# Reworked final normalisation and output stage: gain folded into the last projection's epilogue, one chunk moved to GpSimd, output DMAs reordered

A Trainium2 kernel in Tile, reviewed for correctness before it was run.

## The reference

~~~python
import jax, jax.numpy as jnp
from jax import lax
import numpy as np
import math
import jax
import jax.numpy as jnp
D_MODEL = 1024
BATCH = 1
SEQ = 512
DEPTH = 1
LRU_WIDTH = D_MODEL * 5 // 4
LRU_HEADS = 10
LRU_HEAD_DIM = LRU_WIDTH // LRU_HEADS
LRU_C = 8.0
LRU_CONV = 4
POOL_WIDTH = D_MODEL
POOL_WINDOWS = (2, 4, 8, 16)
POOL_GROUPS = len(POOL_WINDOWS)
POOL_GROUP_DIM = POOL_WIDTH // POOL_GROUPS
N_BRANCHES = 2
IN_WIDTH = LRU_WIDTH + POOL_WIDTH + N_BRANCHES * D_MODEL
D_FF = D_MODEL * 11 // 4
FFN_CONV = 3
RMS_EPS = 1e-6
def rms_norm(x, g):
    x32 = x.astype(jnp.float32)
    y = x32 * lax.rsqrt(jnp.mean(x32 * x32, axis=-1, keepdims=True) + RMS_EPS)
    return (y * g.astype(jnp.float32)).astype(x.dtype)
def depthwise_conv(x, w, b, left):
    k_width = w.shape[0]
    s = x.shape[1]
    xp = jnp.pad(x, ((0, 0), (left, k_width - 1 - left), (0, 0)))
    y = b
    for k in range(k_width):
        y = y + w[k] * xp[:, k:k + s]
    return y
def block_diag(x, w, b):
    bsz, s, _ = x.shape
    h, i, j = w.shape
    y = jnp.einsum('bshi,hij->bshj', x.reshape(bsz, s, h, i), w)
    return y.reshape(bsz, s, h * j) + b
def _lin_combine(left, right):
    a_l, b_l = left
    a_r, b_r = right
    return a_l * a_r, a_r * b_l + b_r
def rglru_direction(xc, wa, ba, wx, bx, lam, reverse):
    x32 = xc.astype(jnp.float32)
    r = jax.nn.sigmoid(block_diag(xc, wa, ba).astype(jnp.float32))
    i = jax.nn.sigmoid(block_diag(xc, wx, bx).astype(jnp.float32))
    log_a = -LRU_C * r * jax.nn.softplus(-lam.astype(jnp.float32))
    a = jnp.exp(log_a)
    b_in = jnp.sqrt(-jnp.expm1(2.0 * log_a)) * (i * x32)
    _, h = lax.associative_scan(_lin_combine, (a, b_in), axis=1, reverse=reverse)
    return h
def multiscale_pool(u):
    bsz, s, width = u.shape
    u32 = u.astype(jnp.float32)
    csum = jnp.concatenate([jnp.zeros((bsz, 1, width), jnp.float32),
                            jnp.cumsum(u32, axis=1)], axis=1)
    t = jnp.arange(s)
    outs = []
    for g, w in enumerate(POOL_WINDOWS):
        sl = slice(g * POOL_GROUP_DIM, (g + 1) * POOL_GROUP_DIM)
        cg = csum[..., sl]
        lo = jnp.clip(t - w // 2, 0, s - 1)
        hi = jnp.clip(t + w // 2 - 1, 0, s - 1)
        win_sum = jnp.take(cg, hi + 1, axis=1) - jnp.take(cg, lo, axis=1)
        count = (hi - lo + 1).astype(jnp.float32)[None, :, None]
        outs.append(win_sum / count - u32[..., sl])
    return jnp.concatenate(outs, axis=-1).astype(u.dtype)
def first_inputs(seed: int = 0) -> dict:
    key = jax.random.key(seed)
    ks = jax.random.split(key, 32)
    f32 = jnp.float32
    L = DEPTH
    def nrm(k, shape, scale):
        return jax.random.normal(k, shape, f32) * scale
    def gain(k, shape):
        return 1.0 + 0.05 * jax.random.normal(k, shape, f32)
    def lru_lambda(k):
        u = jax.random.uniform(k, (L, LRU_WIDTH), f32, 0.9, 0.999)
        s = u ** (1.0 / LRU_C)
        return jnp.log(s) - jnp.log1p(-s)
    return {
        "x": jax.random.normal(ks[0], (BATCH, SEQ, D_MODEL), f32),
        "g_mix": gain(ks[1], (L, D_MODEL)),
        "w_in": nrm(ks[2], (L, D_MODEL, IN_WIDTH), D_MODEL ** -0.5),
        "b_gate": nrm(ks[3], (L, N_BRANCHES * D_MODEL), 0.01),
        "conv_a_w": nrm(ks[4], (L, LRU_CONV, LRU_WIDTH), LRU_CONV ** -0.5),
        "conv_a_b": nrm(ks[5], (L, LRU_WIDTH), 0.01),
        "wa_f": nrm(ks[6], (L, LRU_HEADS, LRU_HEAD_DIM, LRU_HEAD_DIM), LRU_HEAD_DIM ** -0.5),
        "ba_f": nrm(ks[7], (L, LRU_WIDTH), 0.01),
        "wx_f": nrm(ks[8], (L, LRU_HEADS, LRU_HEAD_DIM, LRU_HEAD_DIM), LRU_HEAD_DIM ** -0.5),
        "bx_f": nrm(ks[9], (L, LRU_WIDTH), 0.01),
        "lam_f": lru_lambda(ks[10]),
        "wa_b": nrm(ks[11], (L, LRU_HEADS, LRU_HEAD_DIM, LRU_HEAD_DIM), LRU_HEAD_DIM ** -0.5),
        "ba_b": nrm(ks[12], (L, LRU_WIDTH), 0.01),
        "wx_b": nrm(ks[13], (L, LRU_HEADS, LRU_HEAD_DIM, LRU_HEAD_DIM), LRU_HEAD_DIM ** -0.5),
        "bx_b": nrm(ks[14], (L, LRU_WIDTH), 0.01),
        "lam_b": lru_lambda(ks[15]),
        "w_pool": nrm(ks[16], (L, POOL_GROUPS, POOL_GROUP_DIM, POOL_GROUP_DIM), POOL_GROUP_DIM ** -0.5),
        "b_pool": nrm(ks[17], (L, POOL_WIDTH), 0.01),
        "pool_scale": gain(ks[18], (L, POOL_WIDTH)),
        "p_a": nrm(ks[19], (L, LRU_WIDTH, D_MODEL), LRU_WIDTH ** -0.5),
        "p_b": nrm(ks[20], (L, POOL_WIDTH, D_MODEL), POOL_WIDTH ** -0.5),
        "w_out": nrm(ks[21], (L, D_MODEL, D_MODEL), D_MODEL ** -0.5),
        "g_ffn": gain(ks[22], (L, D_MODEL)),
        "w_up": nrm(ks[23], (L, D_MODEL, 2 * D_FF), D_MODEL ** -0.5),
        "conv_f_w": nrm(ks[24], (L, FFN_CONV, 2 * D_FF), FFN_CONV ** -0.5),
        "conv_f_b": nrm(ks[25], (L, 2 * D_FF), 0.01),
        "w_down": nrm(ks[26], (L, D_FF, D_MODEL), D_FF ** -0.5),
        "g_final": gain(ks[27], (D_MODEL,)),
    }
def first_block(x, g_mix, w_in, b_gate, conv_a_w, conv_a_b, wa_f, ba_f, wx_f, bx_f, lam_f,
              wa_b, ba_b, wx_b, bx_b, lam_b, w_pool, b_pool, pool_scale, p_a, p_b, w_out,
              g_ffn, w_up, conv_f_w, conv_f_b, w_down, g_final):
    for l in range(DEPTH):
        h = rms_norm(x, g_mix[l])
        proj = h @ w_in[l]
        u_a = proj[..., :LRU_WIDTH]
        u_b = proj[..., LRU_WIDTH:LRU_WIDTH + POOL_WIDTH]
        gate_logits = proj[..., LRU_WIDTH + POOL_WIDTH:] + b_gate[l]
        xa = depthwise_conv(u_a, conv_a_w[l], conv_a_b[l], LRU_CONV // 2)
        h_fwd = rglru_direction(xa, wa_f[l], ba_f[l], wx_f[l], bx_f[l], lam_f[l], False)
        h_bwd = rglru_direction(xa, wa_b[l], ba_b[l], wx_b[l], bx_b[l], lam_b[l], True)
        y_a = (h_fwd + h_bwd).astype(x.dtype) @ p_a[l]
        pooled = multiscale_pool(u_b)
        y_b = (block_diag(pooled, w_pool[l], b_pool[l]) * pool_scale[l]) @ p_b[l]
        gates = jax.nn.sigmoid(gate_logits.astype(jnp.float32)).astype(x.dtype)
        merged = gates[..., :D_MODEL] * y_a + gates[..., D_MODEL:] * y_b
        x = x + merged @ w_out[l]
        h = rms_norm(x, g_ffn[l])
        up = depthwise_conv(h @ w_up[l], conv_f_w[l], conv_f_b[l], FFN_CONV // 2)
        act = jax.nn.gelu(up[..., :D_FF], approximate=True) * up[..., D_FF:]
        x = x + act @ w_down[l]
    return rms_norm(x, g_final)
SSM_WIDTH = 512
SSM_GROUP = 16
SSM_GROUPS = SSM_WIDTH // SSM_GROUP
SSM_STATE = 64
ATT_HEADS = 8
ATT_HEAD_DIM = 64
ATT_WIDTH = ATT_HEADS * ATT_HEAD_DIM
KV_LATENT = 128
IDX_HEADS = 4
IDX_HEAD_DIM = 64
TOPK_MAX = 256
Q_BLOCK = 128
FFN_HIDDEN = ((-(-8 * D_MODEL // 3) + 255) // 256) * 256
IN_SIZES = (SSM_WIDTH, ATT_WIDTH, KV_LATENT, IDX_HEADS * IDX_HEAD_DIM, IDX_HEAD_DIM, IDX_HEADS, D_MODEL, D_MODEL)
D_IN = sum(IN_SIZES)
EPS = 1e-6
def rms_norm_2(x, g):
    xf = x.astype(jnp.float32)
    y = xf * lax.rsqrt(jnp.mean(xf * xf, axis=-1, keepdims=True) + EPS)
    return (y * g.astype(jnp.float32)).astype(x.dtype)
def split_cols(z, sizes):
    offs = []
    o = 0
    for s in sizes[:-1]:
        o += s
        offs.append(o)
    return jnp.split(z, offs, axis=-1)
def s5_branch(xs, a_re, a_im, log_dt, b_re, b_im, c_re, c_im, d_skip, w_glu, b_glu):
    bsz, seq, _ = xs.shape
    xg = xs.reshape(bsz, seq, SSM_GROUPS, SSM_GROUP)
    dt = jnp.exp(log_dt)[:, None]
    mag = jnp.exp(a_re * dt)
    ang = a_im * dt
    lb_re = mag * jnp.cos(ang)
    lb_im = mag * jnp.sin(ang)
    den = a_re * a_re + a_im * a_im
    coef_re = ((lb_re - 1.0) * a_re + lb_im * a_im) / den
    coef_im = (lb_im * a_re - (lb_re - 1.0) * a_im) / den
    bb_re = coef_re[..., None] * b_re - coef_im[..., None] * b_im
    bb_im = coef_re[..., None] * b_im + coef_im[..., None] * b_re
    bu_re = jnp.einsum('blgc,gpc->blgp', xg, bb_re)
    bu_im = jnp.einsum('blgc,gpc->blgp', xg, bb_im)
    ar = jnp.broadcast_to(lb_re, bu_re.shape)
    ai = jnp.broadcast_to(lb_im, bu_im.shape)
    def combine(e1, e2):
        a1r, a1i, b1r, b1i = e1
        a2r, a2i, b2r, b2i = e2
        nar = a1r * a2r - a1i * a2i
        nai = a1r * a2i + a1i * a2r
        nbr = a2r * b1r - a2i * b1i + b2r
        nbi = a2r * b1i + a2i * b1r + b2i
        return (nar, nai, nbr, nbi)
    _, _, s_re, s_im = lax.associative_scan(combine, (ar, ai, bu_re, bu_im), axis=1)
    y = jnp.einsum('blgp,gcp->blgc', s_re, c_re) - jnp.einsum('blgp,gcp->blgc', s_im, c_im)
    y = y.reshape(bsz, seq, SSM_WIDTH) + d_skip * xs
    y = jax.nn.gelu(y)
    z = y @ w_glu + b_glu
    val, gate = jnp.split(z, 2, axis=-1)
    return val * jax.nn.sigmoid(gate)
def dsa_branch(q, c_kv, q_idx, k_idx, w_idx, w_uk, w_uv):
    bsz, seq = q.shape[0], q.shape[1]
    topk = min(TOPK_MAX, seq // 4)
    nblk = seq // Q_BLOCK
    q_lat = jnp.einsum('blhd,chd->blhc', q, w_uk) * (ATT_HEAD_DIM ** -0.5)
    w_idx = w_idx * (IDX_HEADS ** -0.5)
    q_idx = q_idx * (IDX_HEAD_DIM ** -0.5)
    def to_blocks(t):
        return jnp.moveaxis(t.reshape((bsz, nblk, Q_BLOCK) + t.shape[2:]), 1, 0)
    key_pos = jnp.arange(seq)
    def one_block(args):
        blk, ql, qi, wi = args
        q_pos = blk * Q_BLOCK + jnp.arange(Q_BLOCK)
        rel = jax.nn.relu(jnp.einsum('bqhd,bkd->bqhk', qi, k_idx).astype(jnp.float32))
        iscore = jnp.einsum('bqhk,bqh->bqk', rel, wi.astype(jnp.float32))
        causal = key_pos[None, :] <= q_pos[:, None]
        iscore = jnp.where(causal[None], iscore, -jnp.inf)
        _, sel = lax.top_k(iscore, topk)
        valid = sel <= q_pos[None, :, None]
        c_sel = jax.vmap(lambda cb, ib: cb[ib])(c_kv, sel)
        logits = jnp.einsum('bqhc,bqkc->bhqk', ql, c_sel).astype(jnp.float32)
        logits = jnp.where(valid[:, None], logits, -jnp.inf)
        p = jax.nn.softmax(logits, axis=-1).astype(c_sel.dtype)
        return jnp.einsum('bhqk,bqkc->bqhc', p, c_sel)
    o = lax.map(one_block, (jnp.arange(nblk), to_blocks(q_lat), to_blocks(q_idx), to_blocks(w_idx)))
    o = jnp.moveaxis(o, 0, 1).reshape(bsz, seq, ATT_HEADS, KV_LATENT)
    out = jnp.einsum('blhc,chd->blhd', o, w_uv)
    return out.reshape(bsz, seq, ATT_WIDTH)
def second_inputs(seed: int = 0) -> dict:
    key = jax.random.key(seed)
    ks = jax.random.split(key, 27)
    f32 = jnp.float32
    def nrm(k, shape, s):
        return jax.random.normal(k, shape, f32) * s
    def gain(k, shape):
        return 1.0 + 0.05 * jax.random.normal(k, shape, f32)
    G, P, Cg = SSM_GROUPS, SSM_STATE, SSM_GROUP
    a_im0 = jnp.broadcast_to(jnp.pi * jnp.arange(P, dtype=f32), (DEPTH, G, P))
    return {
        'x': nrm(ks[0], (BATCH, SEQ, D_MODEL), 1.0),
        'c': nrm(ks[1], (BATCH, D_MODEL), 1.0),
        'w_mod': nrm(ks[2], (DEPTH, D_MODEL, 6 * D_MODEL), 0.5 * D_MODEL ** -0.5),
        'b_mod': nrm(ks[3], (DEPTH, 6 * D_MODEL), 0.01),
        'norm1_g': gain(ks[4], (DEPTH, D_MODEL)),
        'w_in': nrm(ks[5], (DEPTH, D_MODEL, D_IN), D_MODEL ** -0.5),
        'ssm_a_re': -0.5 + nrm(ks[6], (DEPTH, G, P), 0.01),
        'ssm_a_im': a_im0 + nrm(ks[7], (DEPTH, G, P), 0.01),
        'ssm_log_dt': jax.random.uniform(ks[8], (DEPTH, G), f32, math.log(1e-3), math.log(1e-1)),
        'ssm_b_re': nrm(ks[9], (DEPTH, G, P, Cg), (2 * Cg) ** -0.5),
        'ssm_b_im': nrm(ks[10], (DEPTH, G, P, Cg), (2 * Cg) ** -0.5),
        'ssm_c_re': nrm(ks[11], (DEPTH, G, Cg, P), (2 * P) ** -0.5),
        'ssm_c_im': nrm(ks[12], (DEPTH, G, Cg, P), (2 * P) ** -0.5),
        'ssm_d': nrm(ks[13], (DEPTH, SSM_WIDTH), 1.0),
        'w_ssm_glu': nrm(ks[14], (DEPTH, SSM_WIDTH, 2 * D_MODEL), SSM_WIDTH ** -0.5),
        'b_ssm_glu': nrm(ks[15], (DEPTH, 2 * D_MODEL), 0.01),
        'kv_norm_g': gain(ks[16], (DEPTH, KV_LATENT)),
        'idx_k_norm_g': gain(ks[17], (DEPTH, IDX_HEAD_DIM)),
        'w_uk': nrm(ks[18], (DEPTH, KV_LATENT, ATT_HEADS, ATT_HEAD_DIM), KV_LATENT ** -0.5),
        'w_uv': nrm(ks[19], (DEPTH, KV_LATENT, ATT_HEADS, ATT_HEAD_DIM), KV_LATENT ** -0.5),
        'w_attn_proj': nrm(ks[20], (DEPTH, ATT_WIDTH, D_MODEL), ATT_WIDTH ** -0.5),
        'w_out': nrm(ks[21], (DEPTH, D_MODEL, D_MODEL), D_MODEL ** -0.5),
        'norm2_g': gain(ks[22], (DEPTH, D_MODEL)),
        'w_ffn_gate': nrm(ks[23], (DEPTH, D_MODEL, FFN_HIDDEN), D_MODEL ** -0.5),
        'w_ffn_up': nrm(ks[24], (DEPTH, D_MODEL, FFN_HIDDEN), D_MODEL ** -0.5),
        'w_ffn_down': nrm(ks[25], (DEPTH, FFN_HIDDEN, D_MODEL), FFN_HIDDEN ** -0.5),
        'final_g': gain(ks[26], (D_MODEL,)),
    }
def second_block(x, c, w_mod, b_mod, norm1_g, w_in, ssm_a_re, ssm_a_im, ssm_log_dt, ssm_b_re, ssm_b_im, ssm_c_re, ssm_c_im, ssm_d, w_ssm_glu, b_ssm_glu, kv_norm_g, idx_k_norm_g, w_uk, w_uv, w_attn_proj, w_out, norm2_g, w_ffn_gate, w_ffn_up, w_ffn_down, final_g):
    bsz, seq, _ = x.shape
    h = x
    cond = jax.nn.silu(c)
    for layer in range(DEPTH):
        mod = cond @ w_mod[layer] + b_mod[layer]
        shift1, scale1, gate1, shift2, scale2, gate2 = jnp.split(mod[:, None, :], 6, axis=-1)
        u = rms_norm_2(h, norm1_g[layer]) * (1.0 + scale1) + shift1
        xs, q, ckv, qi, ki, wi, ga, gb = split_cols(u @ w_in[layer], IN_SIZES)
        y_ssm = s5_branch(xs, ssm_a_re[layer], ssm_a_im[layer], ssm_log_dt[layer], ssm_b_re[layer], ssm_b_im[layer], ssm_c_re[layer], ssm_c_im[layer], ssm_d[layer], w_ssm_glu[layer], b_ssm_glu[layer])
        y_att = dsa_branch(q.reshape(bsz, seq, ATT_HEADS, ATT_HEAD_DIM), rms_norm_2(ckv, kv_norm_g[layer]), qi.reshape(bsz, seq, IDX_HEADS, IDX_HEAD_DIM), rms_norm_2(ki, idx_k_norm_g[layer]), wi, w_uk[layer], w_uv[layer]) @ w_attn_proj[layer]
        merged = jax.nn.sigmoid(ga) * y_ssm + jax.nn.sigmoid(gb) * y_att
        h = h + gate1 * (merged @ w_out[layer])
        u2 = rms_norm_2(h, norm2_g[layer]) * (1.0 + scale2) + shift2
        ffn = (jax.nn.silu(u2 @ w_ffn_gate[layer]) * (u2 @ w_ffn_up[layer])) @ w_ffn_down[layer]
        h = h + gate2 * ffn
    return rms_norm_2(h, final_g)
def setup_inputs(seed=0):
    out = dict(first_inputs(seed))
    for name, value in second_inputs(seed + 1).items():
        if name != "x":
            out[name + "_2"] = value
    return out
def reference(
    x, g_mix, w_in, b_gate, conv_a_w, conv_a_b, wa_f, ba_f, wx_f, bx_f, lam_f, wa_b, ba_b, wx_b,
    bx_b, lam_b, w_pool, b_pool, pool_scale, p_a, p_b, w_out, g_ffn, w_up, conv_f_w, conv_f_b,
    w_down, g_final, c_2, w_mod_2, b_mod_2, norm1_g_2, w_in_2, ssm_a_re_2, ssm_a_im_2,
    ssm_log_dt_2, ssm_b_re_2, ssm_b_im_2, ssm_c_re_2, ssm_c_im_2, ssm_d_2, w_ssm_glu_2,
    b_ssm_glu_2, kv_norm_g_2, idx_k_norm_g_2, w_uk_2, w_uv_2, w_attn_proj_2, w_out_2, norm2_g_2,
    w_ffn_gate_2, w_ffn_up_2, w_ffn_down_2, final_g_2,
):
    x = first_block(
        x, g_mix, w_in, b_gate, conv_a_w, conv_a_b, wa_f, ba_f, wx_f, bx_f, lam_f, wa_b, ba_b,
        wx_b, bx_b, lam_b, w_pool, b_pool, pool_scale, p_a, p_b, w_out, g_ffn, w_up, conv_f_w,
        conv_f_b, w_down, g_final,
    )
    return second_block(
        x, c_2, w_mod_2, b_mod_2, norm1_g_2, w_in_2, ssm_a_re_2, ssm_a_im_2, ssm_log_dt_2,
        ssm_b_re_2, ssm_b_im_2, ssm_c_re_2, ssm_c_im_2, ssm_d_2, w_ssm_glu_2, b_ssm_glu_2,
        kv_norm_g_2, idx_k_norm_g_2, w_uk_2, w_uv_2, w_attn_proj_2, w_out_2, norm2_g_2,
        w_ffn_gate_2, w_ffn_up_2, w_ffn_down_2, final_g_2,
    )
_drawn_inputs = setup_inputs
def setup_inputs(seed=0):
    import zlib
    import numpy as np
    out = dict(_drawn_inputs(seed))
    spreads = {}
    factors = {'b_gate': 8.0,
     'ba_f': 8.0,
     'bx_f': 8.0,
     'ba_b': 8.0,
     'bx_b': 8.0,
     'b_pool': 8.0,
     'conv_f_b': 7.528,
     'b_mod_2': 5.779,
     'norm1_g_2': 8.0,
     'ssm_a_re_2': 64.0,
     'ssm_a_im_2': 64.0,
     'ssm_log_dt_2': 64.0,
     'ssm_b_re_2': 64.0,
     'ssm_b_im_2': 64.0,
     'ssm_c_re_2': 64.0,
     'ssm_c_im_2': 64.0,
     'b_ssm_glu_2': 46.898,
     'kv_norm_g_2': 8.0,
     'idx_k_norm_g_2': 8.0,
     'norm2_g_2': 3.892}
    for name, (base, spread) in spreads.items():
        noise = np.random.default_rng([zlib.crc32(name.encode()), seed]).standard_normal(out[name].shape)
        drawn = base * np.exp(spread * noise) if base else spread * noise
        out[name] = jnp.asarray(drawn.astype(out[name].dtype))
    for name, factor in factors.items():
        out[name] = (out[name] * factor).astype(out[name].dtype)
    return out
~~~

## The kernel before

This version passed the check below.

Parts that the change does not touch are left out, as marked.

~~~python
from contextlib import ExitStack, nullcontext
import numpy as np
import concourse.bass as bass
import concourse.tile as tile
from concourse import mybir
from concourse._compat import with_exitstack
F32 = mybir.dt.float32
F32R = mybir.dt.float32r
I32 = mybir.dt.int32
ACT = mybir.ActivationFunctionType
ALU = mybir.AluOpType
PSUM = bass.MemoryType.PSUM
P = 128
S = 512
D = 1024
ND = D // P
LRU_HEADS = 10
NFIRST = 4
POOL_WINDOWS = (2, 4, 8, 16)
FF1 = 2816
NB = 34
NR = 4
NW = 6
TAIL = 3
WARM = 8
PACE = (9, 15, 9, 16, 8, 13)
NT = 9
MODJ = 16
SQD = 0
SQG = 1
HP = (99, 18, 99, 19)
HE = 3
HG = 1
EARLY = (4, 2)
# ... lines 35 to 40 left out
MOD = "1 0 41 1 0 0"
STD = 2
EARLYAC = 3
SEQ = """
# ... lines 45 to 49 left out
EPS = 1e-6
VEC_NAMES = (
    "g_mix", "b_gate", "conv_a_w", "conv_a_b", "ba_f", "bx_f", "ba_b", "bx_b", "lam_f", "lam_b",
    "b_pool", "pool_scale", "g_ffn", "conv_f_w", "conv_f_b", "g_final", "b_mod_2", "norm1_g_2",
    "b_ssm_glu_2", "norm2_g_2", "final_g_2",
)
def vec_layout(inputs):
# ... lines 57 to 66 left out
def layout(inputs):
# ... lines 68 to 108 left out
    def gp(v):
        return v.reshape(16, 2, 64).transpose(1, 2, 0).reshape(P, 16)
    dsk = np.broadcast_to(a["ssm_d_2"][0].reshape(1, 16, 32), (4, 16, 32)).transpose(0, 2, 1).reshape(P, 16)
    r["s5v"] = np.ascontiguousarray(np.concatenate([
        gp(a["ssm_a_re_2"][0]), gp(a["ssm_a_im_2"][0]),
        gp(np.broadcast_to(a["ssm_log_dt_2"][0][:, None], (32, 64))), dsk], axis=1))
    r["s5m"] = np.ascontiguousarray(np.concatenate(
        [a[n][0].reshape(16, 2, 64, 16).transpose(1, 2, 0, 3).reshape(P, 256)
# ... lines 117 to 124 left out
    for g, w in enumerate(POOL_WINDOWS):
        for j in range(w // 2):
            edge[g, j] = w / (w // 2 + j)
            edge[g, 15 - j] = w / (w // 2 + j + 1)
    r["edge"] = np.ascontiguousarray(np.broadcast_to(edge.reshape(1, 64), (P, 64)))
    r["ident"] = np.eye(P, dtype=np.float32)
    return r
@with_exitstack
def block_kernel(ctx: ExitStack, tc: tile.TileContext, I, O, voff, stop=None):
    nc = tc.nc
    const = ctx.enter_context(tc.tile_pool(name="const", bufs=1))
    wp = ctx.enter_context(tc.tile_pool(name="wp", bufs=3))
    bp = ctx.enter_context(tc.tile_pool(name="bp", bufs=NB))
    dp = ctx.enter_context(tc.tile_pool(name="dp", bufs=1, space=bass.MemoryType.DRAM))
    tp = ctx.enter_context(tc.tile_pool(name="tp", bufs=NT))
    sp = ctx.enter_context(tc.tile_pool(name="sp", bufs=8))
    pm = ctx.enter_context(tc.tile_pool(name="pm", bufs=6, space=PSUM))
    pa = ctx.enter_context(tc.tile_pool(name="pa", bufs=2, space=PSUM))
    dma = nc.sync.dma_start
    V = nc.vector
    A = nc.scalar
    G = nc.gpsimd
    def act(out, in_, func, **kw):
        return A.activation(out, in_, func, **kw)
    def T(name="t"):
        return tp.tile([P, 528], F32, name=name, tag="T")
    def duo(dt=F32, name="duo"):
        return bp.tile([P, 2, S], dt, name=name, tag="B")
# ... lines 153 to 155 left out
    def mm_ps(name="ps"):
        return pm.tile([P, S], F32, name=name, tag="mm")
    def aux_ps(name="pax"):
        return pa.tile([P, S], F32, name=name, tag="aux")
    def pair_tiles(n, name):
        ts = [duo(F32R, f"{name}{k}") for k in range(n)]
        return [(t[:, 0, :], t[:, 1, :]) for t in ts]
    def split(pair, src, eng="act"):
        hi, lo = pair
        if eng == "act":
            act(hi, src, ACT.Copy)
        else:
            V.tensor_copy(hi, src)
        V.tensor_sub(lo, src, hi.bitcast(F32))
    last = {}
    def behind(key):
        return tc.issue_after(last[key]) if key in last else nullcontext()
    def mark(key, i_):
        last[key] = getattr(i_, "ins", i_)
    def split_scaled(pair, src, g, key="h"):
        hi, lo = pair
        mark(key, act(hi, src, ACT.Copy, scale=g))
        V.scalar_tensor_tensor(lo, src, g, hi.bitcast(F32), ALU.mult, ALU.subtract)
    def wdma(src, ncols):
        raw = wp.tile([P, 1024], F32, name="wr", tag="wr", bufs=NR)
        with behind("x"):
            dma(raw[:, :ncols], src)
        return raw
    def wunit():
        return [wp.tile([P, 512], F32R, name=n, tag=n, bufs=NW) for n in ("wh", "wl")]
    def hilo(pair, raw, eng=None):
        hi, lo = pair
        act(hi, raw, ACT.Copy)
        (eng or V).tensor_sub(lo, raw, hi.bitcast(F32))
    def wload(src, ncols, sub=512, raw=None, home="w", eng=None):
        if raw is None:
            raw = wdma(src, ncols)
        parts = []
        for c0 in range(0, ncols, sub):
            c1 = min(c0 + sub, ncols)
            if home == "w":
                wh = wp.tile([P, 512], F32R, name="wh", tag="wh", bufs=NW)
                wl = wp.tile([P, 512], F32R, name="wl", tag="wl", bufs=NW)
            else:
                wd = duo(F32R, "wd")
                wh, wl = wd[:, 0, :], wd[:, 1, :]
            act(wh[:, :c1 - c0], raw[:, c0:c1], ACT.Copy)
            (eng or V).tensor_sub(wl[:, :c1 - c0], raw[:, c0:c1], wh[:, :c1 - c0].bitcast(F32))
            parts.append((c0, wh, wl))
        return parts
# ... lines 206 to 218 left out
    KCH = {8: ((0, 8),), 10: ((0, 5), (5, 5)), 22: ((0, 8), (8, 8), (16, 6)), 4: ((0, 4),)}
# ... lines 220 to 229 left out
    HALF = (slice(0, S // 2), slice(S // 2, S))
    def load_jobs(jobs, kt, **kw):
        return [list(wchunks(wname, m, kt, **kw)) for wname, m in jobs]
    def gemm_halves(w, xs, pace=()):
        kt = len(xs)
        n = len(w)
        ps = [mm_ps() for _ in range(max(2, n))]
        for hf, sl in enumerate(HALF):
            for j in range(n):
                p = ps[hf if n == 1 else j]
                for k0, kn, wc in w[j]:
                    for k in range(kn):
                        x = tuple(x[:, sl] for x in xs[k0 + k])
                        held = [key for n0, key in pace if (hf * n + j) * kt + k0 + k >= n0]
                        with behind(held[-1]) if held else nullcontext():
                            mm3(p[:, sl], cols(wc, k * P), x, k0 + k == 0, k0 + k == kt - 1)
                yield j, hf, p
    def norm_in(dst, src, sc, sh, bc, sl, k0=0, k1=ND, los=None, raw=None):
        los = {} if los is None else los
        for k in range(k0, k1):
            t = T("ut")[:, sl]
            with tc.issue_after(los[k - 2]) if k >= 2 else nullcontext():
                V.scalar_tensor_tensor(t, src[k][:, sl], sc[:, k:k + 1], bc, ALU.mult, ALU.mult)
            hi, lo = (x[:, sl] for x in dst[k])
            act(hi, t, ACT.Identity, bias=sh[:, k:k + 1])
            i_ = V.scalar_tensor_tensor(lo, t, sh[:, k:k + 1], hi.bitcast(F32), ALU.add, ALU.subtract)
            los[k] = getattr(i_, "ins", i_)
            if raw is not None:
                act(raw[k][:, sl], t, ACT.Identity, bias=sh[:, k:k + 1])
        return los
    def wino_tokens(xs, raw):
# ... lines 261 to 264 left out
        for c in range(n // 2):
            r = [raw[i][:, :, :] for i in (c, n // 2 + c)]
            lo, hi = ([x[:, :, h] for x in r] for h in HALF)
            def q(name):
                return T(name)[:, :S].rearrange("p (a n) -> p a n", a=2)
            def keep(i, src):
                d = duo(F32R, "wt")
                v = [d[:, p, :].rearrange("p (a n) -> p a n", a=2) for p in range(2)]
                hilo(v, src)
                t[i] += [tuple(x[:, a, :] for x in v) for a in range(2)]
            t1 = q("wt1")
# ... lines 276 to 287 left out
    def product(o, w, x, start, stop):
        n = len(x)
        for k in range(n):
            mm3(o, [y[:, k * P:(k + 1) * P] for y in w], x[k], start and k == 0, stop and k == n - 1, skip_group_check=not start)
    def wino_parts(a, b):
        n = 512
# ... lines 294 to 309 left out
    def wino_run(srcs, tok, done, lead=2):
# ... lines 311 to 320 left out
        for i in range(len(srcs)):
# ... lines 322 to 328 left out
            product(ra, w11, b11, True, True)
            act(s13[:, h0], ra, ACT.Copy)
            product(rp, w12, b21, True, True)
            got.append(next(nxt))
            product(rc, ws1, t1, True, True)
            act(s25[:, h1], rc, ACT.Copy)
            product(ra, ws2, t2, False, True)
            act(s25[:, h0], ra, ACT.Copy)
            product(rq, w22, t4, True, True)
            got.append(next(nxt))
            product(rc, ws4, b22, False, True)
            product(ra, ws3, t3, False, True)
            got.append(next(nxt))
            act(s13[:, h1], ra, ACT.Copy)
            o = duo(name="gu")
            V.tensor_add(o[:, :, h0], pb_.rearrange("p (a n) -> p a n", a=2), s13.rearrange("p (a n) -> p a n", a=2))
# ... lines 345 to 348 left out
    vecs = const.tile([P, nv], F32, name="vecs")
    def vec(name, k, n=1):
        return vecs[:, voff[name] + k:voff[name] + k + n]
    ones = const.tile([P, P], F32, name="ones")
    G.memset(ones, 1.0)
    warm = const.tile([P, 1], F32, name="warm")
# ... lines 355 to 358 left out
    spill = dp.tile([ND, P, S], F32, name="spill")
    spill2 = dp.tile([ND, P, S], F32, name="spill2")
    def small(n, name, dt=F32, bufs=None):
        return sp.tile([P, n], dt, name=name, tag=f"s{n}")
# ... lines 363 to 380 left out
    def rsqrt_act(x, n):
# ... lines 382 to 386 left out
        V.scalar_tensor_tensor(t, t, -0.5, x, ALU.mult, ALU.mult)
        mark("rsq", V.scalar_tensor_tensor(y, t, 1.5, y, ALU.add, ALU.mult))
        return y
    def rsqrt(x, n):
# ... lines 391 to 394 left out
        t = small(n, "rq_t")
        src = yi.bitcast(F32)
        for _ in range(3):
            V.tensor_mul(t, src, src)
            V.scalar_tensor_tensor(t, t, -0.5, x, ALU.mult, ALU.mult)
            V.scalar_tensor_tensor(y, t, 1.5, src, ALU.add, ALU.mult)
            src = y
        return y
    def ahead(srcs, n=3):
        got = {}
        def get(m):
            for k in range(m, min(m + n, len(srcs))):
                if k not in got:
                    got[k] = T("xr")[:, :S]
                    dma(got[k], srcs[k])
            return got.pop(m)
        return get
    def warm_sqrt(sums):
        act(warm, sums.parts[0][None][-1][:, 0:1], ACT.Sqrt)
    class TokenSums:
        def __init__(self, n=1):
            self.parts = [{None: []} for _ in range(n)]
        def add(self, tile_, which=0, hf=None, fold=True, eng=None, **kw):
            sl = slice(0, S) if hf is None else HALF[hf]
            sq = T("sq")[:, :S]
            act(sq[:, sl], tile_[:, sl], ACT.Square, **kw)
            parts = self.parts[which]
            prev = parts.get(hf, parts[None])
            if fold and prev:
                (eng or V).tensor_add(sq[:, sl], sq[:, sl], prev[-1][:, sl])
                prev = []
            parts[hf] = prev + [sq]
        def reduce(self, hf=None):
            ps = aux_ps("ps_ss")
            jobs = []
            for j, parts in enumerate(self.parts):
                for i in range(4) if hf is None else (2 * hf, 2 * hf + 1):
                    jobs += [(n, 4 * j + i, sq[:, i * P:(i + 1) * P]) for n, sq in enumerate(parts[hf])]
            jobs.sort(key=lambda t: t[0])
            for n, (_, c, sq) in enumerate(jobs):
                mark("ss", nc.tensor.matmul(ps[:, c:c + 1], sq, ones[:, 0:1], start=n == 0, stop=n == len(jobs) - 1))
            return ps
    def rms_rs(sums, hf=None):
        c0, n = (0, 4) if hf is None else (2 * hf, 2)
        rsq = rsqrt if hf is None else rsqrt_act
        ms = small(n, "ms")
        V.tensor_scalar(ms, sums.reduce(hf)[:, c0:c0 + n], 1.0 / D, EPS, ALU.mult, ALU.add)
        return rsq(ms, n)
    def row_ps(rs, n=4):
        ps = aux_ps("ps_rs")
        for i in range(n):
            mark("rs", nc.tensor.matmul(ps[:, i * P:(i + 1) * P], rs[:, i:i + 1].broadcast_to([P, P]), ident,
                                        start=True, stop=True))
        return ps[:, :n * P]
    def row_bcast(rs, tag):
        bc = const.tile([P, S], F32, name=tag, tag="rsbc")
        act(bc, row_ps(rs), ACT.Copy)
        return bc
    def rms_bcast(sums):
        return row_bcast(rms_rs(sums), "rsbc")
# ... lines 455 to 460 left out
    SQE = G if SQG else V
    xt = [(T("x") if k else x0)[:, :S] for k in range(4)] + duos(4, "x")
    def dma_next(out, in_):
        with behind("x"):
            mark("x", dma(out, in_))
    for k in range(ND):
        dma_next(xt[k] if k else x0[:, :S + ND], I["x"][k] if k else I["x0"])
        if k % 2 == 0:
            w_first = wp.tile([P, 1024], F32, name="wr", tag="wr", bufs=NR)
# ... lines 470 to 474 left out
    ident = const.tile([P, P], F32, name="ident")
    edge = const.tile([P, 64], F32, name="edge")
    cmask = const.tile([P, P], F32, name="cmask")
    g_rows = const.tile([P, 192], F32, name="g_rows")
    with behind("x"):
        dma(vecs, I["vecs"])
        dma(ident, I["ident"])
        dma(edge, I["edge"])
        dma(cmask, I["cmask"])
        dma(g_rows, I["g_rows"].broadcast_to([P, 192]))
    for k in range(ND):
        for m in range(NFIRST):
            mm3(ps_first[m], [x[:, m * P:(m + 1) * P] for x in first[k][1:]], h[k], k == 0, k == ND - 1)
    for k in range(ND):
        with behind(f"h{min(k + SQD, ND - 1)}"):
            sums.add(xt[k], eng=SQE if k < 4 else V)
    rs1 = rms_bcast(sums)
    hb_gate = const.tile([P, 16], F32, name="hb_gate")
    V.tensor_scalar_mul(hb_gate, vec("b_gate", 0, 16), 0.5)
    hb_lru = const.tile([P, 40], F32, name="hb_lru")
    V.tensor_scalar_mul(hb_lru, vec("ba_f", 0, 40), 0.5)
    lam = vec("lam_f", 0, 20)
    c2 = const.tile([P, 20], F32, name="c2")
    nc2 = const.tile([P, 20], F32, name="nc2")
# ... lines 499 to 522 left out
    def lru_in(hd):
# ... lines 524 to 526 left out
        xa = T("xa")[:, :S]
        act(xa, u, ACT.Identity, scale=vec("conv_a_w", 20 + hd), bias=vec("conv_a_b", hd))
        for k, off in ((0, -2), (1, -1), (3, 1)):
            lo, hi = max(0, -off), S - max(0, off)
            V.scalar_tensor_tensor(xa[:, lo:hi], u[:, lo + off:hi + off], vec("conv_a_w", 10 * k + hd),
                                   xa[:, lo:hi], ALU.mult, ALU.add)
        pr = pair_tiles(1, "xap")[0]
        split(pr, xa, "dve")
        lru[hd] = (pr, xa)
    def lru_gates(hd):
# ... lines 537 to 542 left out
        for d in range(2):
            ps_r = aux_ps()
            mm3(ps_r, cols(wg, (hh * 4 + 2 * d) * P), pr, True, True)
            tr = T("tr")[:, :S]
            act(tr, ps_r, ACT.Tanh, scale=0.5, bias=hb_lru[:, 20 * d + hd:20 * d + hd + 1])
            ps_i = aux_ps()
            mm3(ps_i, cols(wg, (hh * 4 + 2 * d + 1) * P), pr, True, True)
            ti = T("ti")[:, :S]
            act(ti, ps_i, ACT.Tanh, scale=0.5, bias=hb_lru[:, 20 * d + 10 + hd:20 * d + 11 + hd])
            ci = 10 * d + hd
            act(at[:, d, :], tr, ACT.Exp, scale=nc2[:, ci:ci + 1], bias=nc2[:, ci:ci + 1])
            act(st[:, d, :], tr, ACT.Tanh, scale=c2[:, ci:ci + 1], bias=c2[:, ci:ci + 1])
            act(tt[:, d, :], at[:, d, :], ACT.Square)
            V.scalar_tensor_tensor(st[:, d, :], tt[:, d, :], 1.0, st[:, d, :], ALU.add, ALU.mult)
            V.scalar_tensor_tensor(tt[:, d, :], ti, 1.0, xa, ALU.add, ALU.mult)
        lru[hd] = (at, st, tt)
    def lru_scan(hd):
        at, st, tt = lru.pop(hd)
        act(st, st, ACT.Sqrt, scale=0.25)
        V.tensor_mul(tt, tt, st)
        V.tensor_tensor_scan(st[:, 0, :], at[:, 0, :], tt[:, 0, :], 0.0, ALU.mult, ALU.add)
# ... lines 564 to 596 left out
    def pool_out(g):
        pl = plt.pop(g)
        wl = wload(I["w_pool"][g], 512)
        for mm in range(2):
# ... lines 601 to 603 left out
            m = 2 * g + mm
            V.tensor_scalar(ybf[m], ps, vec("b_pool", m), vec("pool_scale", m), ALU.add, ALU.mult)
    def gate_tanh(out, m):
        ps = gemm("w_in", 18 + m, h)
        V.tensor_mul(out, ps, rs1)
        act(out, out, ACT.Tanh, scale=0.5, bias=hb_gate[:, m:m + 1])
    gta = duos(ND, "gta")
    t2 = duos(ND, "t2")
# ... lines 612 to 625 left out
    modv = const.tile([P, 48], F32, name="modv")
    hb_glu = const.tile([P, 8], F32, name="hb_glu")
    V.tensor_scalar_mul(hb_glu, vec("b_ssm_glu_2", 8, 8), 0.5)
    cond = {}
    def make_cond():
        c, t = (duo(name=n).rearrange("p a b -> p (a b)") for n in ("cond", "ctmp"))
        dma(c, I["c_2"].broadcast_to([P, D]))
        act(t, c, ACT.Tanh, scale=0.5)
        V.scalar_tensor_tensor(c, t, 1.0, c, ALU.add, ALU.mult)
        V.tensor_scalar_mul(c, c, 0.5)
        cond[0] = c
    make_cond()
    def mod_dot(j):
        wm = wp.tile([P, D], F32, name="wm", tag="wr", bufs=NR)
        dma(wm, I["w_mod"][j])
        V.tensor_tensor_reduce(wm, wm, cond[0], 1.0, 0.0, ALU.mult, ALU.add, modv[:, j:j + 1])
    MODS = [int(c) for c in MOD.split()]
# ... lines 643 to 660 left out
    for m in range(ND):
# ... lines 662 to 664 left out
        V.scalar_tensor_tensor(xn, ps, 0.5, xr, ALU.mult, ALU.add)
        dma(O["out"][m] if stop == "x1" else spill[m], xn)
        sums.add(xn)
        mod_step(1)
# ... lines 669 to 671 left out
    for k in range(ND):
        split_scaled(h[k], x1[k], vec("g_ffn", k))
    rs2 = rms_bcast(sums)
    Fr = [duo(name=f"Fr{i}") for i in range(2)]
    Fi = [duo(name=f"Fi{i}") for i in range(2)]
    BPT = [[duo(name=f"BPT{d}{i}") for i in range(2)] for d in range(2)]
    CP = [[duo(name=f"CP{d}{i}") for i in range(2)] for d in range(2)]
    Kz = [duo(name=f"Kz{i}") for i in range(2)]
    BP = [[duo(name=f"BP{d}{i}") for i in range(2)] for d in range(2)]
    C0 = duo(name="C0")
    s5m = duo(name="s5m")
    s5v = const.tile([P, 64], F32, name="s5v")
    s5t = const.tile([P, 40 * 16], F32, name="s5t")
# ... lines 685 to 690 left out
    mag4 = sv("mag4")
    def cmul(outr, outi, ar, ai, br, bi, tr, ti, eng=V, neg=False):
        eng.tensor_mul(tr, ai, bi)
        eng.tensor_mul(ti, ai, br)
        eng.tensor_mul(outi, ar, bi)
        eng.tensor_tensor(outi, outi, ti, ALU.add)
        eng.tensor_mul(outr, ar, br)
        eng.tensor_tensor(outr, outr, tr, ALU.subtract)
    def s5_vectors():
        with behind("x"):
            dma(s5v, I["s5v"])
        dma(s5m.rearrange("p a b -> p (a b)"), I["s5m"])
        are, aim, ldt = (s5v[:, 16 * i:16 * i + 16] for i in range(3))
        dt, t0, t1, t2_, t3 = (sv(n) for n in ("dt", "t0", "t1", "t2", "t3"))
# ... lines 705 to 766 left out
    def s5_phasor():
        for hf in range(2):
# ... lines 769 to 772 left out
            while m < P:
                sh = [P, 8, m]
                br, bi = fr[:, :, m - 1:m].broadcast_to(sh), fi[:, :, m - 1:m].broadcast_to(sh)
                ta = T("pha")[:, :8 * m].rearrange("p (a n) -> p a n", n=m)
                tb = T("phb")[:, :8 * m].rearrange("p (a n) -> p a n", n=m)
                cmul(fr[:, :, m:2 * m], fi[:, :, m:2 * m], fr[:, :, 0:m], fi[:, :, 0:m], br, bi, ta, tb, eng=G)
                m *= 2
    def bc16(v):
        return v[:, :, None].broadcast_to([P, 16, 16])
    def c3(i):
        return s5m.rearrange("p a b -> p (a b)")[:, 256 * i:256 * i + 256].rearrange("p (a c) -> p a c", c=16)
    def t16(name):
        return T(name)[:, :256].rearrange("p (a c) -> p a c", c=16)
    def blk(t, j, g2, hf):
        v = t[hf].rearrange("p a (b j g c) -> p (a b) j g c", j=4, g=2, c=16)
        return v[64 * g2:64 * g2 + 64, :, j, g2, :]
    def place(t, j, a, b, op, eng):
        for g2 in range(2):
            for hf in range(2):
                sl = (slice(64 * g2, 64 * g2 + 64), slice(8 * hf, 8 * hf + 8))
                o = blk(t, j, g2, hf)
                if b is None:
                    eng.tensor_copy(o, a[sl])
                else:
                    eng.tensor_tensor(o, a[sl], b[sl], op)
    def s5_b():
        bbr, bbi = t16("bbr"), t16("bbi")
# ... lines 800 to 815 left out
    def s5_c():
        nci = t16("nci")
        V.tensor_scalar_mul(nci, c3(3), -1.0)
        for d, src in ((0, c3(2)), (1, nci)):
            for g2 in range(2):
                sl = slice(64 * g2, 64 * g2 + 64)
                V.tensor_copy(c0v(d)[sl, :, g2, :], src[sl])
        for j in range(4):
            lr, li = bc16(sv(f"l{j + 1}r")), bc16(sv(f"l{j + 1}i"))
# ... lines 825 to 839 left out
    def s5_bt(q):
        for d in range(2):
            pt = aux_ps("pbt")
            for i in range(4):
                nc.tensor.transpose(pt[:, i * P:(i + 1) * P], pslice(BP[d], 4 * q + i), ident)
            act(quad(BPT[d], q), pt, ACT.Copy)
    def s5_k(q):
        ph = mm_ps("ph")
# ... lines 848 to 854 left out
        kr = T("kr")[:, :P]
        act(kr, ph[:, :P], ACT.Copy)
        G.dma_start(kd[q], kr)
        for j in range(4):
# ... lines 859 to 863 left out
    kd = dp.tile([4, P, P], F32, name="kd")
# ... lines 865 to 869 left out
    def up_conv(m):
# ... lines 871 to 873 left out
        y = T("yf")[:, :S]
        act(y, u, ACT.Identity, scale=vec("conv_f_w", 44 + m), bias=vec("conv_f_b", m))
        V.scalar_tensor_tensor(y[:, 1:S], u[:, 0:S - 1], vec("conv_f_w", m), y[:, 1:S], ALU.mult, ALU.add)
        V.scalar_tensor_tensor(y[:, 0:S - 1], u[:, 1:S], vec("conv_f_w", 88 + m), y[:, 0:S - 1], ALU.mult, ALU.add)
        return y
    for j in range(NF1):
# ... lines 880 to 890 left out
    m1 = const.tile([P, 4], F32, name="m1")
    B1 = mvec(0, 0, 8)
    A1 = const.tile([P, ND], F32, name="A1")
    G1 = const.tile([P, ND], F32, name="G1")
    u = pair_tiles(ND, "u")
    def after_down(m, ps, xr, hf=None):
        sl = slice(0, S) if hf is None else HALF[hf]
        V.tensor_add(x2[m][:, sl], ps[:, sl], xr[:, sl])
        sums.add(x2[m], 0, hf, hf != 1)
        sums.add(x2[m], 1, hf, hf != 1, scale=vec("g_final", m))
        if hf != 0:
            dma(O["out"][m] if stop == "x2" else spill[m], x2[m])
    for m in range(ND - 1):
        xr = residual(m)
        after_down(m, gemm("w_down", m, ac), xr)
        mod_step(3)
        if m < S5E:
            s5_parts[m]()
    V.tensor_add(modv[:, 0:24], modv[:, 0:24], vec("b_mod_2", 0, 24))
    V.scalar_tensor_tensor(A1, mvec(1, 0, 8), 1.0, vec("norm1_g_2", 0, 8), ALU.add, ALU.mult)
    V.tensor_mul(A1, A1, vec("g_final", 0, 8))
    V.tensor_scalar_mul(G1, mvec(2, 0, 8), 0.5)
    xr = residual(ND - 1)
# ... lines 914 to 923 left out
    jobs = load_jobs([("w_down", ND - 1)], NF1)
    w = load_jobs([("w_qi", 0), ("w_qi", 1), ("w_q", 0)], ND, eng=G)
    for _, hf, ps in gemm_halves(jobs, ac, ((NF1 + PACE[0], "ss"), (NF1 + PACE[1], "rs"))):
        with behind("rsq") if hf else nullcontext():
            after_down(ND - 1, ps, xr, hf)
        if hf == 0:
# ... lines 930 to 939 left out
    for j, hf, ps in gemm_halves(w, u, ((HP[0], "ss"), (HP[1], "rs"))):
        if hf == 1 and j == 2:
            split(qp[0], ps)
        elif hf == 1:
            for d in range(2):
                a, b = slice(64 * d, 64 * d + 64), slice(64 - 64 * d, P - 64 * d)
                q = qs[2 * j + d]
                act(q[a], ps[a], ACT.Copy)
                V.tensor_sub(q[b], ps[a], q[a].bitcast(F32))
    gT = {}
    def do_gate(m):
# ... lines 951 to 953 left out
        ps = gemm("w_g2", m, u)
        act(gT[m], ps, ACT.Tanh, scale=0.5)
    U2 = [duo(name=f"U2{i}") for i in range(2)]
    xd = dp.tile([4, P, S], F32, name="xd")
    def do_xs():
# ... lines 959 to 965 left out
        for q in range(4):
            xt_ = T("xst")[:, :S]
            act(xt_.rearrange("p (j n) -> p n j", j=4), psx[q].rearrange("p (n j) -> p n j", j=4), ACT.Copy)
            G.dma_start(xd[q], xt_)
            for j in range(4):
# ... lines 971 to 974 left out
    wsc = const.tile([P, 16], F32, name="wsc")
# ... lines 976 to 993 left out
    def cki_norm():
# ... lines 995 to 1001 left out
        for i in range(4):
            V.scalar_tensor_tensor(ctf[:, i * P:(i + 1) * P], ckv_[:, i, 0:128], r8[:, i:i + 1], g_rows[:, 0:128],
                                   ALU.mult, ALU.mult)
            for d in range(2):
                V.scalar_tensor_tensor(knd[:, i * P + 64 * d:i * P + 64 * d + 64], ckv_[:, i, 128:192], r8[:, 4 + i:5 + i],
                                       g_rows[:, 128:192], ALU.mult, ALU.mult)
        for dst, src in ((cT, ctf), (knT, knd)):
            pt = aux_ps("pt")
            for i in range(4):
                nc.tensor.transpose(pt[:, i * P:(i + 1) * P], src[:, i * P:(i + 1) * P], ident)
            split(dst, pt)
    isc, wk = {}, {}
# ... lines 1014 to 1030 left out
    def do_topk(qt, r0, r1):
        w = (qt + 1) * P
        for r in range(r0, r1):
            src = isc[qt] if r == 0 else wk[qt]
            m8 = small(8, "m8")
            V.max(m8, src)
            V.match_replace(wk[qt], m8, src, -3.0e38)
        if r1 == 16:
            V.tensor_tensor(wk[qt], wk[qt], isc[qt], ALU.is_lt)
# ... lines 1040 to 1042 left out
    def do_v(q):
# ... lines 1044 to 1057 left out
        for t in (Wr, Wi):
            for i in range(4):
                pr = 4 * q + i
                sl = pslice(t, pr)
                V.tensor_tensor_scan(sl, mag4[:, pr:pr + 1].broadcast_to([P, P]), sl, 0.0, ALU.mult, ALU.add)
    Sr = [duo(name=f"Sr{i}") for i in range(2)]
    Si = [duo(name=f"Si{i}") for i in range(2)]
# ... lines 1065 to 1076 left out
    def do_y(q):
# ... lines 1078 to 1084 left out
        ysb = T("ysb")[:, :S]
        act(ysb, py, ACT.Copy)
        pt = aux_ps("pyt")
        yv = ysb.rearrange("p (a j c) -> p j a c", j=4, c=32)
        yj = T("yj")[:, :S]
        act(yj.rearrange("p (j a c) -> p j a c", j=4, c=32), yv, ACT.Copy)
        for j in range(4):
            nc.tensor.transpose(pt[:, j * P:(j + 1) * P], yj[:, j * P:(j + 1) * P], ident)
# ... lines 1093 to 1095 left out
    def do_glu(m):
# ... lines 1097 to 1101 left out
        zb = T("zb")[:, :S]
        act(zb, ps[0], ACT.Identity, bias=vec("b_ssm_glu_2", m))
        tg = T("tg")[:, :S]
        act(tg, ps[1], ACT.Tanh, scale=0.5, bias=hb_glu[:, m:m + 1])
        V.scalar_tensor_tensor(zb, tg, 1.0, zb, ALU.add, ALU.mult)
        V.scalar_tensor_tensor(gT[m], gT[m], 1.0, zb, ALU.add, ALU.mult)
# ... lines 1108 to 1121 left out
    def do_val(kb):
# ... lines 1123 to 1125 left out
        mm3(ps, [x[:, kb * P:(kb + 1) * P] for x in cT], cols(wuv[0], 0, 512), True, True)
        act(vt[kb], ps, ACT.Copy)
    at_ = pair_tiles(4, "at")
    probs = {}
    def att_probs(qt, hq):
        w = (qt + 1) * P
        for i in range(4):
# ... lines 1133 to 1142 left out
            sm = small(1, "sm")
            act(e, e, ACT.Exp, scale=-1.0, bias=nm, accum_out=sm)
            rc = small(1, "rc")
            V.reciprocal(rc, sm)
            act(e, e, ACT.Copy, scale=rc)
            probs[qt, hq, i] = e
    def att_out(qt, hq):
        ex = [probs.pop((qt, hq, i)) for i in range(4)]
        po = aux_ps("po")
        for kb in range(qt + 1):
# ... lines 1153 to 1155 left out
            pp = T("pT")[:, :S]
            act(pp, pt, ACT.Copy)
            for i in range(4):
                hd, d = 4 * hq + i, i % 2
                nc.tensor.matmul(po[64 * d:64 * d + 64, (i // 2) * P:(i // 2 + 1) * P], vt[kb][:, 64 * hd:64 * hd + 64],
                                 pp[:, i * P:(i + 1) * P], start=kb == 0 and i < 2, stop=kb == qt and i >= 2)
        for i in range(2):
            split([x[:, qt * P:(qt + 1) * P] for x in at_[2 * hq + i]], po[:, i * P:(i + 1) * P])
# ... lines 1164 to 1166 left out
    step2 = {
        "g": do_gate, "q": do_q, "l": do_key, "v": do_val, "V": do_v, "S": do_score, "D": do_demod, "Y": do_y,
        "T": lambda k: do_topk(k // 4, 4 * (k % 4), 4 * (k % 4) + 4), "A": lambda k: att_probs(*divmod(k, 2)),
        "B": lambda k: att_out(*divmod(k, 2)), "z": do_glu, "C": lambda k: (cki_mm, cki_norm)[k](), "X": lambda k: do_xs(),
        "P": lambda k: (*s5_parts[S5E:], s5_c, s5_zero)[k](), "R": s5_bt, "K": s5_k, "f": residual_scale,
    }
    for st_ in SEQ2.split():
        step2[st_[0]](int(st_[1:]))
    mg = pair_tiles(ND, "mg2")
    for c in range(4):
        w = wload(I["w_proj"][c], 1024)
        for mm in range(2):
            m = 2 * c + mm
            ps = mm_ps()
            for k in range(4):
                mm3(ps, cols(w, mm * 512 + k * P), at_[k], k == 0, k == 3)
            t = gT[8 + m]
            V.scalar_tensor_tensor(t, t, 1.0, ps, ALU.add, ALU.mult)
            V.scalar_tensor_tensor(t, gT[m], 0.5, t, ALU.mult, ALU.add)
            split(mg[m], t)
    hx = duos(ND, "hx")
    sums = TokenSums()
    residual = ahead([spill[m] for m in range(ND)])
    B2 = mvec(3, 0, 8)
    A2 = const.tile([P, ND], F32, name="A2")
    u2 = pair_tiles(ND, "u2")
    def after_out(m, ps, hf=None):
        sl = slice(0, S) if hf is None else HALF[hf]
        V.scalar_tensor_tensor(hx[m][:, sl], ps[:, sl], G1[:, m:m + 1], hx[m][:, sl], ALU.mult, ALU.add)
        sums.add(hx[m], 0, hf, (m, hf) != (ND - 1, 1))
        if hf != 0:
            dma(O["out"][m] if stop == "h1" else spill2[m], hx[m])
    def add_x1(m):
        V.scalar_tensor_tensor(hx[m], residual(m), vec("g_final", m), bcf[0], ALU.mult, ALU.mult)
    for m in range(ND - TAIL):
        add_x1(m)
        after_out(m, gemm("w_out_2", m, mg))
    V.tensor_add(modv[:, 24:40], modv[:, 24:40], vec("b_mod_2", 24, 16))
    V.scalar_tensor_tensor(A2, mvec(4, 0, 8), 1.0, vec("norm2_g_2", 0, 8), ALU.add, ALU.mult)
    for m in range(ND - TAIL, ND):
        add_x1(m)
    warm_sqrt(sums)
    bch = []
    urd = [duo(name=f"ur{i}") for i in range(4)]
    ur = [urd[k // 2][:, k % 2, :] for k in range(ND)]
    jobs = load_jobs([("w_out_2", m) for m in range(ND - TAIL, ND)], ND)
    w = load_jobs([("w_ffn_gate_2", 0), ("w_ffn_up_2", 0), ("w_ffn_gate_2", 1)], ND, home="B", eng=(G if HG else V))
    for j, hf, ps in gemm_halves(jobs, mg, ((TAIL * ND + PACE[2], "ss"), (TAIL * ND + PACE[3], "rs"))):
        with behind("rsq") if hf else nullcontext():
            after_out(ND - TAIL + j, ps, hf)
        if (j, hf) == (TAIL - 1, 0):
            bch.append(row_ps(rms_rs(sums, hf), 2))
            los = norm_in(u2, hx, A2, B2, bch[0], HALF[0], 0, EARLY[1], raw=ur)
    if stop == "h1":
        return
    norm_in(u2, hx, A2, B2, bch[0], HALF[0], EARLY[1], ND, los, raw=ur)
    bch.append(row_ps(rms_rs(sums, 1), 2))
    norm_in(u2, hx, A2, B2, bch[1], HALF[1], raw=ur)
    fr = duos(NF1, "fr")
    head = [None] * 3
    for j, _, ps in gemm_halves(w, u2, ((HP[2], "ss"), (HP[3], "rs"))):
        head[j] = ps
    for j in range(STD):
        psg = head[2 * j]
        act(fr[j], psg, ACT.Silu)
        psu = head[1] if j == 0 else gemm("w_ffn_up_2", j, u2, eng=G if j < HE else None)
        V.tensor_mul(fr[j], fr[j], psu)
        if j == 0:
            tok = wino_tokens(u2, urd)
    ac = []
    def gu_done(i, g, up):
        act(g, g, ACT.Silu)
        V.tensor_mul(fr[STD + i], g, up)
        if i == NF1 - STD - 3:
            for k in range(EARLYAC):
                ac.extend(pair_tiles(1, "ac2"))
                split(ac[k], fr[k])
    wino_run([(I["w_ffn_gate_2"][j], I["w_ffn_up_2"][j]) for j in range(STD, NF1)], tok, gu_done)
    V.tensor_add(modv[:, 40:48], modv[:, 40:48], vec("b_mod_2", 40, 8))
    for j in range(EARLYAC, NF1):
        ac += pair_tiles(1, "ac2")
        split(ac[j], fr[j])
    hfd = [duo(name=f"hf{i}") for i in range(4)]
    hf2 = [hfd[m // 2][:, m % 2, :] for m in range(ND)]
    sums = TokenSums()
    residual = ahead([spill2[m] for m in range(ND)])
    def after_ffn(m, ps, xr, hf=None):
        sl = slice(0, S) if hf is None else HALF[hf]
        V.scalar_tensor_tensor(hf2[m][:, sl], ps[:, sl], mvec(5, m), xr[:, sl], ALU.mult, ALU.add)
        sums.add(hf2[m], 0, hf, hf != 1)
        if hf is None and m < ND - 2:
            act(hf2[m], hf2[m], ACT.Copy, scale=vec("final_g_2", m))
    ps2 = [mm_ps() for _ in range(2)]
    for (k0, kn, w0), (_, _, w1) in zip(*(wchunks("w_ffn_down_2", m, NF1) for m in range(2))):
        for k in range(kn):
            for m, w in ((0, w0), (1, w1)):
                mm3(ps2[m], cols(w, k * P), ac[k0 + k], k0 + k == 0, k0 + k == NF1 - 1)
    for m in range(ND - 1):
        xr = residual(m)
        after_ffn(m, gemm("w_ffn_down_2", m, ac) if m > 1 else ps2[m], xr)
    xr = residual(ND - 1)
    warm_sqrt(sums)
    bco = []
    for _, hf, ps in gemm_halves(load_jobs([("w_ffn_down_2", ND - 1)], NF1), ac, ((NF1 + PACE[4], "ss"), (NF1 + PACE[5], "rs"))):
        with behind("rsq") if hf else nullcontext():
            after_ffn(ND - 1, ps, xr, hf)
        bco.append(row_ps(rms_rs(sums, hf), 2))
    for sl, bc in zip(HALF, bco):
        for c in range(3):
            o = hfd[c][:, :, sl]
            V.tensor_mul(o, o, bc[:, None, :].broadcast_to([P, 2, S // 2]))
            (A.dma_start if c % 2 else dma)(O["out"][2 * c:2 * c + 2, :, sl].rearrange("k p s -> p k s"), o)
        for m in (6, 7):
            o = hf2[m][:, sl]
            V.scalar_tensor_tensor(o, o, vec("final_g_2", m), bc, ALU.mult, ALU.mult)
            (A.dma_start if m == 6 else dma)(O["out"][m][:, sl], o)
def kernel(**inputs):
    import concourse.bacc as bacc
    from concourse.bass_utils import run_bass_kernel_spmd
    arrays = layout(inputs)
    voff, _ = vec_layout(inputs)
    nc = bacc.Bacc("TRN2", target_bir_lowering=False, num_devices=1)
    I = {k: nc.dram_tensor(f"in_{k}_dram", v.shape, F32, kind="ExternalInput").ap() for k, v in arrays.items()}
    O = {"out": nc.dram_tensor("out_0_dram", (ND, P, S), F32, kind="ExternalOutput").ap()}
    with tile.TileContext(nc, schedule_with_timeline_sim=True) as tc:
        block_kernel(tc, I, O, voff)
    r = run_bass_kernel_spmd(nc, [{f"in_{k}_dram": v for k, v in arrays.items()}], core_ids=[0])
    got = np.asarray(r.results[0]["out_0_dram"])
    return np.ascontiguousarray(got.reshape(D, S).T)[None]
~~~

## The change

The final gain `final_g_2` is now applied to every row of `hf2` right after its squares are taken, so the closing stage needs only the per-token scale. That leaves four uniform multiplies of two rows each per half. Three run on VectorE straight from PSUM, and the fourth runs on GpSimd from an SBUF copy of the scale row. The output DMAs alternate between the sync and ScalarE queues, with the GpSimd chunk's DMA kept behind chunk 1's on the ScalarE queue.

~~~diff
--- before.py
+++ after.py
@@ -1253,10 +1253,9 @@
     def after_ffn(m, ps, xr, hf=None):
         sl = slice(0, S) if hf is None else HALF[hf]
         V.scalar_tensor_tensor(hf2[m][:, sl], ps[:, sl], mvec(5, m), xr[:, sl], ALU.mult, ALU.add)
         sums.add(hf2[m], 0, hf, hf != 1)
-        if hf is None and m < ND - 2:
-            act(hf2[m], hf2[m], ACT.Copy, scale=vec("final_g_2", m))
+        act(hf2[m][:, sl], hf2[m][:, sl], ACT.Copy, scale=vec("final_g_2", m))
     ps2 = [mm_ps() for _ in range(2)]
     for (k0, kn, w0), (_, _, w1) in zip(*(wchunks("w_ffn_down_2", m, NF1) for m in range(2))):
         for k in range(kn):
             for m, w in ((0, w0), (1, w1)):
@@ -1271,16 +1270,17 @@
         with behind("rsq") if hf else nullcontext():
             after_ffn(ND - 1, ps, xr, hf)
         bco.append(row_ps(rms_rs(sums, hf), 2))
     for sl, bc in zip(HALF, bco):
-        for c in range(3):
+        rows = T("rows")[:, :S // 2]
+        act(rows, bc, ACT.Copy)
+        for c, src, eng, queue in ((0, bc, V, dma), (1, bc, V, A.dma_start), (3, rows, G, A.dma_start), (2, bc, V, dma)):
             o = hfd[c][:, :, sl]
-            V.tensor_mul(o, o, bc[:, None, :].broadcast_to([P, 2, S // 2]))
-            (A.dma_start if c % 2 else dma)(O["out"][2 * c:2 * c + 2, :, sl].rearrange("k p s -> p k s"), o)
-        for m in (6, 7):
-            o = hf2[m][:, sl]
-            V.scalar_tensor_tensor(o, o, vec("final_g_2", m), bc, ALU.mult, ALU.mult)
-            (A.dma_start if m == 6 else dma)(O["out"][m][:, sl], o)
+            eng.tensor_mul(o, o, src[:, None, :].broadcast_to([P, 2, S // 2]))
+            with behind("out1") if c == 3 else nullcontext():
+                i_ = queue(O["out"][2 * c:2 * c + 2, :, sl].rearrange("k p s -> p k s"), o)
+            if c == 1:
+                mark("out1", i_)
 def kernel(**inputs):
     import concourse.bacc as bacc
     from concourse.bass_utils import run_bass_kernel_spmd
     arrays = layout(inputs)
~~~

## The check

The check is the build for the chip, then a run in the instruction-level simulator with its race detector on. The run must end, and the outputs must be finite and agree with the reference within bounds. The ways it can end:

A. it passes
B. a data race: two accesses to the same memory (SBUF, PSUM or DRAM) that nothing orders, a PSUM bank conflict among them
C. a semaphore race: a wait that different increments can meet, or an increment or clear that is not ordered with a wait and can change what the wait sees
D. deadlock or hang: instructions wait on each other for ever, whether the build finds the cycle, the simulator stops, or the run times out
E. NaN or inf turns up in an output or on the way
F. wrong values: finite, but they differ from the reference by more than the check allows
G. a read of memory that was never written or still holds another tile's data, or an access out of bounds
H. the build refuses the kernel: no space, an operand or instruction that the hardware rules do not allow, or a check of the builder such as low-precision accumulation
I. the chip stops the program with an error

## The review, before the run

**Gain applied exactly once.** The old code scaled rows 0 to 5 in `after_ffn` and rows 6 and 7 in the closing `scalar_tensor_tensor`. The new code scales all eight in `after_ffn`, and the closing loop contains no `final_g_2`.
- Row 7 arrives as `hf` 0 and 1, with `sl` covering columns 0–255 and 256–511, so each column is scaled once.
- The mean square must use unscaled values. `sums.add(hf2[m], 0, hf, hf != 1)` traces its Square before the in-place Copy. Both run on ScalarE over the same bytes, so the write-after-read is tracked.
- `reduce` and `warm_sqrt` read the `sq` tiles, never `hf2`. A `Copy` with a per-partition scale was already in use for rows 0 to 5.

**Coverage of the output.** The chunks are 0, 1, 3, 2 in each of two halves. `hfd[c]` holds rows 2c and 2c+1, and the DMA writes `O["out"][2 * c:2 * c + 2, :, sl]`. That makes eight disjoint writes covering all rows and columns. The `k p s -> p k s` view is unchanged.

**PSUM bank of `bc`.** This place deserves the least trust. ScalarE (`act(rows, bc, ACT.Copy)`) and VectorE (three `tensor_mul`) now read the same bank. The Trainium skill, "PSUM — Partial Sum Buffer", says even two reads of one bank and quadrant collide.
- Both accesses go through one tile, and the framework serialises same-bank pairs of two engines within a tensor.
- The passing version already relies on this. In `att_out`, `split(..., po[:, i * P:(i + 1) * P])` lets ScalarE's read for `i=1` meet VectorE's read for `i=0` in the same bank.
- GpSimd gets `rows`, which is in SBUF, so it has no PSUM operand.

**`aux` slots (2).** The sequence is ss0, rs0, ss1, rs1. ss0 frees its slot for ss1 once `ms` is read, and ss1 frees that slot for rs1. rs0 stays in the other slot until its half is output. No later tile needs it, so the extra reader cannot close a cycle.

**`T` slots (9).** Each `rows` is a `[P, 528]` tile of the shared tag and adds no space. Live at the end are the full `sq`, the two half `sq` tiles, perhaps an `xr`, and two `rows`, about six. `rows` comes after every other `T` tile in code order, and no earlier instruction waits on it. The first half's output may start later, which affects only time.

**GpSimd multiply.** `o` and `rows` are both fp32 in SBUF with shape `[P, 2, 256]`, and `rows` is broadcast over the middle dimension. `cmul(..., eng=G)` already uses `G.tensor_mul` with broadcast operands. All 256 columns of `rows` are written before the read. The waits on ScalarE's row copy and on the gain copies of rows 6 and 7 follow from tile accesses.

**Queue ordering.** `mark("out1", i_)` runs at `c == 1`, before `behind("out1")` at `c == 3` in the same pass, and both DMAs are `A.dma_start`. The added edge therefore joins two instructions on one engine, in trace order. The second pass marks again before using it. Chunk 3's DMA may hold ScalarE's queue while GpSimd finishes, but that multiply needs the first half's `rows` and the gain copies of rows 6 and 7 over those columns, which were issued earlier. The second half's `rows` is not in its chain, so there is no cycle.

**Pacing edges.** `behind("rsq")` around the second `after_ffn` constrains VectorE instructions only. The new ScalarE copy receives no edge from it. The paced matmuls wait on the first half's `ss` and `rs` matmuls, which do not depend on the gain copy.

**Numerics.** The product is still x·g·rs in fp32, so only rounding can differ for rows 6 and 7. No semaphore is written by hand.

Chances: A 94%, B 2%, C 0.5%, D 1%, E 0.3%, F 0.7%, G 0.5%, H 0.8%, I 0.2%.

Forecast: A.

## The result

The version passed the check. It also gave the right result on a Trainium2 chip.

## Which parts matter

Each of these was run through the same check:

- the change without its part at lines 1257 to 1258 (from `if hf is None and m < ND - 2:`) of the kernel before: gave wrong values ("output 0 (1, 512, 1024): relative error 2.342e-02 (under 2e-2 is asked for); farthest at (0, 310, 930): -5.790894985198975 for -6.358296871185303")
- the change without its part at lines 1275 to 1282 (from `for c in range(3):`) of the kernel before: gave wrong values ("output 0 (1, 512, 1024): relative error 2.364e-02 (under 2e-2 is asked for); farthest at (0, 310, 930): -6.981247901916504 for -6.358296871185303")

## Why

**The gain balance, decided by two runs.** The change has two halves that must travel together. `act(hf2[m][:, sl], hf2[m][:, sl], ACT.Copy, scale=vec("final_g_2", m))` adds the gain for rows 6 and 7, and the new closing loop drops the `scalar_tensor_tensor` that used to apply it there.

With the `after_ffn` part left out, those two rows never get the gain. The check reported 2.342e-02, with -5.790895 where -6.358297 was wanted. With the closing-loop part left out, they get the gain twice. The check reported 2.364e-02, with -6.981248 at the same element.

Channel 930 lies in row 930 // 128 = 7. The ratios are 6.358297 / 5.790895 = 1.0980 and 6.981248 / 6.358297 = 1.0980. One missing and one extra factor of the same gain explain both figures. Rows 0 to 5 are scaled once in `after_ffn` in the old code and the new, so neither run disturbs them.

The total also fits. A gain spread of 0.05 on two rows of eight gives about 0.05 · sqrt(2/8) = 0.025.

**Squares before the gain.** `sums.add(hf2[m], 0, hf, hf != 1)` stands before the in-place Copy. Its Square reads the bytes that the Copy overwrites, so the tracked write-after-read keeps that order. The row sums come from the `sq` tiles only.

Swapping the two lines would put the gain inside the mean square, which the reference does not do. With gains near 1 ± 0.05 averaged over 1024 channels, the row scale would move by a few tenths of a percent, by estimate. That is below the 2e-2 bound, so this check would probably not show the slip. It was not run.

**The scale row in PSUM.** `act(rows, bc, ACT.Copy)` on ScalarE and the three VectorE multiplies read one `aux` tile. Same-bank accesses of two engines to one tensor are serialised, and the race detector raised nothing.

The GpSimd multiply takes `rows`, an SBUF copy. Passing `bc` there would have been refused, because GpSimd has no PSUM port; the Trainium skill, "PSUM — Partial Sum Buffer", says that such an operand fails the verifier. That slip was not run. The VectorE multiplies each have one PSUM input, which the same rules permit.

**Slots.** Near the end the nine-slot `T` pool holds at most three `sq` tiles, a residual and two `rows`. Each `rows` is requested after the `T` tiles of the projection, and nothing earlier waits for it. The two `aux` slots pass through ss0, rs0, ss1 and rs1; ss0 is read before rs0 is written, so one slot is free for the second-half sums while rs0 is held.

**Queue edge.** In each pass `mark("out1", i_)` at chunk 1 comes before `behind("out1")` at chunk 3, and both DMAs are `A.dma_start`. The edge runs forward in code order. In each pass chunk 3's multiply waits on that half's `rows` and on the gain copies, none of which stand behind its own DMA in code order.

**Coverage.** Chunks 0, 1, 3 and 2 in two halves write every row and column once. A chunk number left out, or replaced by a repeat of another, would leave two rows unwritten.

**Not settled.** Both partial runs show only the effect of the gain. No run separates the GpSimd move, the row copy, the queue choice or the `out1` edge, so it is not shown whether the edge is needed for anything.

## On a chip

The Trainium skill, "PSUM — Partial Sum Buffer", says that two engines on one bank and quadrant at once raise an error and can return wrong data, so the ScalarE and VectorE reads of `bc` depend on the inserted ordering holding on silicon. A run on a Trainium2 chip gave the right result, which closes this for that run only; nothing shown measures how close the two reads come.

## The review in hindsight

The forecast was right. The step that decided it was "Gain applied exactly once", which followed each row through both halves of the change and each column of row 7 through both values of `hf`. The two partial runs confirm that this was the balance to check: leaving out either half gave wrong values at row 7, by the same factor in opposite directions.

The PSUM paragraph also did its work. It named the new pair of readers and closed the doubt with an access pattern that the passing version already had.

One small flaw is real. The numerics line gave no sizes. Two rows with a wrong gain exceed the bound only narrowly, and squares taken after the gain would probably stay under it. The review was right that the Square comes first, but it did not say that the check would probably not have caught the reverse.

## What to carry to other kernels

When a factor moves from one stage to another, count for every row how often it is applied, including rows that had a special path; here leaving out either half of the move gave wrong values. Put a number on the slip and compare it with the bound, since a wrong gain with a spread of 0.05 about one, on a quarter of the rows, exceeded 2e-2 only by a little. When work on a PSUM operand moves to GpSimd, look for the SBUF copy, and for what orders that copy against other engines reading the same bank.
